# A change to a kernel

A Trainium2 kernel in raw Bass. Each change is traced through the code before it is run; then its result is given, and at the end why.

## The inputs

From the reference program:

~~~python
D_MODEL = 1024
BATCH = 1
SEQ = 1024
DEPTH = 1
HEAD_DIM = 64
SSM_WIDTH = 3 * D_MODEL // 8
FFT_WIDTH = D_MODEL // 4
ATT_WIDTH = D_MODEL - SSM_WIDTH - FFT_WIDTH
SSM_GROUP = 16
SSM_GROUPS = SSM_WIDTH // SSM_GROUP
SSM_STATE = 64
FFT_HEADS = FFT_WIDTH // HEAD_DIM
N_Q_HEADS = ATT_WIDTH // HEAD_DIM
N_KV_HEADS = 2
GQA_GROUP = N_Q_HEADS // N_KV_HEADS
KV_WIDTH = N_KV_HEADS * HEAD_DIM
IN_WIDTH = SSM_WIDTH + FFT_WIDTH + ATT_WIDTH + 2 * KV_WIDTH
WINDOW = 128
BLOCK = 128
KV_SPAN = 3 * BLOCK
D_FF = ((8 * D_MODEL // 3 + 255) // 256) * 256
DT_MIN = 1e-3
DT_MAX = 1e-1
RMS_EPS = 1e-6
NEG_INF = -1e30
PLE_DIM = 256
A_Q_HEADS = 8
A_KV_HEADS = 2
A_GROUP = A_Q_HEADS // A_KV_HEADS
A_WINDOW = 128
B_HEADS = 8
B_PATTERNS = ((128, 1), (512, 4), (2048, 16))
N_HEADS_TOTAL = A_Q_HEADS + B_HEADS
A_Q = A_Q_HEADS * HEAD_DIM
A_KV = A_KV_HEADS * HEAD_DIM
B_W = B_HEADS * HEAD_DIM
D_IN = A_Q + 2 * A_KV + 3 * B_W
D_MIX = A_Q + B_W
D_FF_2 = 2816
NUM_BUCKETS = 32
def setup_inputs(seed=0):
    out = dict(first_inputs(seed))
    for name, value in second_inputs(seed + 1).items():
        if name != "x":
            out[name + "_2"] = value
    return out
def setup_inputs(seed=0):
    import zlib
    import numpy as np
    out = dict(_drawn_inputs(seed))
    spreads = {}
    factors = {'b_ada': 2.981,
     'lam_re': 64.0,
     'log_dt': 24.352,
     'conv_b': 8.0,
     'ffn1_post_g_2': 3.534,
     'sinks_2': 8.0,
     'ffn2_pre_g_2': 3.091,
     'ffn2_post_g_2': 4.49,
     'ple_pre_g_2': 23.616,
     'lam_im': 8.0,
     'b_re': 8.0,
     'b_im': 8.0,
     'c_re': 8.0,
     'c_im': 8.0,
     'ple_post_g_2': 3.883}
    for name, (base, spread) in spreads.items():
        noise = np.random.default_rng([zlib.crc32(name.encode()), seed]).standard_normal(out[name].shape)
        drawn = base * np.exp(spread * noise) if base else spread * noise
        out[name] = __import__('jax').numpy.asarray(drawn.astype(out[name].dtype))
    for name, factor in factors.items():
        out[name] = (out[name] * factor).astype(out[name].dtype)
    return out
~~~

## The kernel

This version passes the check below. Parts that the changes do not touch are left out, as marked.

~~~python
from contextlib import ExitStack
import concourse.bass as bass
from concourse import mybir
F32, F32R = mybir.dt.float32, mybir.dt.float32r
ACT, ALU, AX = mybir.ActivationFunctionType, mybir.AluOpType, mybir.AxisListType
P = 128
KB = 1024
SBUF0 = 16512
SEQ, D, HD = 1024, 1024, 64
KT = D // P
TT = SEQ // P
FF = 2816
FT = FF // P
SSM_W, G, GC, NST, GSUB = 384, 24, 16, 64, 4
CH = 8
# ... lines 16 to 18 left out
NBUF = 3
# ... lines 20 to 41 left out
class Chain:
    def __init__(self, e, sem, base=0, passed=None):
        self.e, self.sem, self.base, self.passed, self.n = e, sem, base, passed, 0
    def then(self, ins):
        ins.then_inc(self.sem, 1)
        self.n += 1
        if self.passed:
            wait_alone(self.e, self.sem, self.base + self.n, self.passed)
        else:
            self.e.wait_ge(self.sem, self.base + self.n)
# ... lines 52 to 59 left out
def build(nc, t, out, last=6):
    ctx = ExitStack()
    with ctx:
        def at(name, shape, dt, off):
            return nc.alloc_sbuf_tensor_at(name, shape, dt, offset=SBUF0 + int(off))
        sems = {}
        def S(name):
            if name not in sems:
                sems[name] = ctx.enter_context(nc.semaphore(name))
            return sems[name]
        def dram(name, shape):
            return nc.dram_tensor(name, shape, F32, kind="Internal").ap()
        R1, R2, R3 = 88 * KB, 152 * KB, 200 * KB
# ... lines 73 to 81 left out
        act1 = at("act1", [P, SEQ], F32, R3)
        ident = at("ident", [P, P], F32, R3 + 4096)
        vec = at("vec", [P, 384], F32, R3 + 4608)
        mod = at("mod", [P, 48], F32, R3 + 6144)
        gain1 = at("gain1", [P, 32], F32, R3 + 6336)
# ... lines 87 to 93 left out
        xn = at("xn", [P, TT, D], F32, 0)
# ... lines 95 to 107 left out
        PS = ctx.enter_context(nc.psum_tensor("PS", [P, 8, 512], F32))
        PSr = PS[:].rearrange("p b n -> p (b n)")
# ... lines 110 to 118 left out
        G_GLU = seg("glu", "glu", t["w_glu"][0].rearrange("(k p) n -> p k n", p=P), 1)
# ... lines 120 to 129 left out
        for _ in range(2):
# ... lines 131 to 142 left out
        def load_chunk(e, kind, ap, i, g, b):
            wait_alone(e, S("w_used"), g + 1 - NBUF, S("idc"))
            dst = w_view(b, "cols" if kind == "pair" else kind, "raw")
            for h in range(2):
                if kind == "cols":
                    to, src = dst[:, 4 * h:4 * h + 4, :], ap[:, 4 * h:4 * h + 4, ds(i * 256, 256)]
                elif kind == "pair":
                    to, src = dst[:, :, h * P:h * P + P], ap[:, :, ds(i * P + h * FF, P)]
                elif kind == "rows":
                    to, src = dst[:, h, :], ap[ds(i, 1), :, h, :].rearrange("o p n -> p (o n)")
                else:
                    to, src = (dst[:, 0:2, :], ap[:, 0:2, :]) if h == 0 else (dst[:, 2, :], ap[:, 2, :])
# ... lines 155 to 161 left out
        def stream_split(e, first, end):
            def body(i, j, turn, g0, n, both=True):
                b = (g0 + j) % NBUF
                if both:
                    wait_alone(e, S(f"w_loaded{b}"), turn * 32 + 32 * ((g0 + j) // NBUF + 1), S("idc"))
                    e.tensor_copy(w_hi[b][:, 0:n], w_raw[b][:, 0:n]).then_inc(S("w_hi"), 1)
                wait_alone(e, S("w_hi"), i + (g0 + 1), S("idc"))
                e.tensor_tensor(w_lo[b][:, 0:n], w_raw[b][:, 0:n], w_hi[b][:, 0:n].bitcast(F32), ALU.subtract)\
                 .then_inc(S("w_split"), 1)
            end = min(end, g_end)
            if first <= G_DFT < end:
                stream_split(e, first, G_DFT)
                repeat(e, min(end, G_GLU) - G_DFT, NBUF, lambda i, j, turn: body(i, j, turn, G_DFT, 2048, False))
                first = min(end, G_GLU)
            if first <= G_GLU < end:
                stream_split(e, first, G_GLU)
                body(0, 0, 0, G_GLU, 3 * SSM_W)
                first = G_GLU + 1
            if first < end:
                repeat(e, end - first, NBUF, lambda i, j, turn: body(i, j, turn, first, 2048))
        rows_of = vector_rows(t)
        VC, r0 = {}, 0
        for name, ap in rows_of:
# ... lines 185 to 206 stand in the diff
            n = 0
            for name, ap in rows_of:
                r, done = VC[name], 0
                while done < ap.shape[0]:
                    k = min(ap.shape[0] - done, P - (r + done) % P)
                    e.dma_start(vrow[(r + done) % P:(r + done) % P + k, (r + done) // P, :],
                                ap[done:done + k, :]).then_inc(S("vr_ld"), 16)
                    done += k
                    n += 1
# ... lines 216 to 242 stand in the diff
                e.dma_start(sx[1][:, h * NST:(h + 1) * NST], t["lam_im"][0].rearrange("d g p -> (d g) p"))\
                 .then_inc(S("sp_ld"), 16)
            e.dma_start(ldt[:, 0:1], t["log_dt"][0].rearrange("d (g o) -> (d g) o", o=1)).then_inc(S("sp_ld"), 16)
# ... lines 246 to 308 stand in the diff
            e.wait_ge(S("sp_dt"), 1)
            ts = lambda o, i, s0, s1, *ops: ch.then(e.tensor_scalar(o, i, s0, s1, *ops))
            tt = lambda o, a, b, op: ch.then(e.tensor_tensor(o, a, b, op))
# ... lines 312 to 374 left out
            for k in range(2, CH + 1):
                r1, i1, r, i = pw[:, PR + 1, :], pw[:, PI + 1, :], pw[:, PR + k - 1, :], pw[:, PI + k - 1, :]
                tt(U, r, r1, ALU.mult)
                tt(V, i, i1, ALU.mult)
                tt(pw[:, PR + k, :], U, V, ALU.subtract)
                tt(U, r, i1, ALU.mult)
# ... lines 381 to 418 stand in the diff
        def prep_act_end(e):
            e.wait_ge(S("gr"), 1)
            e.dma_start(grow.rearrange("a (r c) -> (a r) c", c=P), gr16[:]).then_inc(S("gr_st"), 16)
        POST = [(post_m, grow[0], None, False), (post_f, grow[1], None, False),
# ... lines 423 to 438 left out
        def post_load_act(e, p):
            b, g, bias, _ = POST[p]
            src = t["x"][0] if p == 0 else xs
# ... lines 442 to 448 left out
        def post_sq_act(e, p, T):
            b, _, bias, half = POST[p]
            if bias is None:
                wait_rows(e, p, T)
                src = ys(T)
            else:
                e.wait_ge(S("n_y"), (p // 4) * 8 + T + 1)
                src = b.y[:]
# ... lines 457 to 461 left out
        def post_dve(e, p, T):
            b, _, bias, _ = POST[p]
            e.wait_ge(S("x_ld"), 16 * n_loads(p))
            src = ys(T)
            if bias is not None:
                if bias == "gate":
                    e.wait_ge(S("gs"), T + 1)
                    wait_rows(e, p, T)
                    e.tensor_tensor(b.y[:], src, gs[:, T % 4, :], ALU.mult).then_inc(S("n_y"), 1)
                else:
                    wait_rows(e, p, T)
                    e.tensor_tensor(b.y[:], src, b.bias[:], ALU.add).then_inc(S("n_y"), 1)
                src = b.y[:]
# ... lines 475 to 480 left out
            e.tensor_tensor(b.x[:, T, :], b.x[:, T, :], b.tmp[:], ALU.add).then_inc(S("n_x"), 1)
# ... lines 482 to 484 left out
            e.dma_start(dst[T * P:(T + 1) * P, :], POST[p][0].x[:, T, :]).then_inc(S("x_st"), 16)
        def norm_rows(n):
# ... lines 487 to 493 stand in the diff
            e.activation(act1[:], norm_rows(n)[:, T, :], ACT.Square, accum_out=stat[:, 3, T:T + 1]).then_inc(S("m_sq"), 1)
            e.wait_ge(S("m_sq"), n * 8 + T + 1)
            e.activation(stat[:, 4, T:T + 1], stat[:, 3, T:T + 1], ACT.Sqrt, bias=epsc[:, 0:1], scale=1.0 / D)\
# ... lines 497 to 500 left out
        def norm_scale_act(e, n, T):
            e.wait_ge(S("m_r"), n * 8 + T + 1)
            e.activation(xn[:, T, :], norm_rows(n)[:, T, :], ACT.Copy, scale=stat[:, 5, T:T + 1]).then_inc(S("m_xn"), 1)
        def norm_scale_dve(e, n, T):
            if n == 0:
                e.wait_ge(S("m_sq"), T + 1)
            e.tensor_scalar(xn[:, T, :], norm_rows(n)[:, T, :], stat[:, 5, T:T + 1], None, ALU.mult).then_inc(S("m_xd"), 1)
        def norm0_rows_dve(e):
            for T in range(TT):
                norm_r_dve(e, 0, T)
            e.wait_ge(S("m_r"), TT)
            for T in range(1, TT, 2):
                norm_scale_dve(e, 0, T)
        def norm_pe(e, n):
            for hf in range(2):
# ... lines 516 to 519 left out
                for k in range(KT):
                    q = n * 16 + hf * KT + k
                    if hf or k >= 4:
                        e.wait_ge(S("ht_f"), q - 3)
                        if n > 1:
                            e.wait_ge(S("ht_lo"), q - 3)
                    for i in range(4):
                        mm = e.transpose(PS[:, k % 4, i * P:(i + 1) * P], xn[:, hf * 4 + i, k * P:(k + 1) * P], ident[:])
                    mm.then_inc(S("ht_t"), 1)
# ... lines 529 to 535 stand in the diff
                if n > 1:
                    if q == 0:
# ... lines 538 to 542 left out
                wait(e, S("ht_lo"), n * 16 + q - 1)
# ... lines 544 to 558 left out
                e.tensor_tensor(h_lo[o], fold[q % 2][:], h_hi[o].bitcast(F32), ALU.subtract).then_inc(S("ht_lo"), 1)
# ... lines 560 to 604 left out
        def split_a(e, p, grp, m, j0, act):
            s0 = DN_S[p] + grp * 11
            b = (s0 + j0) % 3
            src = aT[:].rearrange("p (m k) n -> p m k n", k=2)[:, ds(m, 1), :, grp * 512:(grp + 1) * 512]\
# ... lines 609 to 734 left out
        def up_dve(e, f):
            def chunk(i, j, turn):
# ... lines 737 to 739 left out
                if f:
                    e.wait_ge(S("f_act"), i + (2 * FT + 1 + FT * (f - 1)))
                    e.tensor_tensor(a, act1[:], val, ALU.mult).then_inc(S("f_out"), 1)
# ... lines 743 to 751 left out
                e.wait_ge(S("f_gelu"), i + 1)
                e.wait_ge(S("f_tap"), i * 4 + 4)
# ... lines 754 to 767 stand in the diff
        Z2 += [(7 + c, "v", 0, 256, 4 * h, 4, P + 256 * c) for c in range(2) for h in range(2)]
        ZS = [(Z1, G_Z1), (Z2, G_Z2)]
# ... lines 770 to 790 stand in the diff
                e.wait_ge(S("z_lo"), z_count(z, w + 1, "qkv") + (len(Z_TO_DRAM[0]) if z else 0))
        def z_all_freed(e, z):
            for w in range(len(ZS[z][0]) - 4, len(ZS[z][0])):
                z_freed(e, z, w)
# ... lines 795 to 801 stand in the diff
                e.wait_ge(S("w_split"), g + 1)
                if w >= 4:
# ... lines 804 to 810 stand in the diff
                                   k == 0, k == KT - 1)
# ... lines 812 to 818 stand in the diff
                mm.then_inc(S("w_used") if end else S("z_rdy"), 1)
        def z_wait(e, z, c, end, inner):
            if end:
                e.wait_ge(S("w_used"), ZS[z][1] + c + 1)
            else:
                e.wait_ge(S("z_rdy"), inner + 1)
        def z_bias(z, kind, to):
            return 0.0 if z == 0 or kind == "v" else vcol("b_in", to if to < 5 else to + 1)
        def z_store(e, q, kind, to, width, t0, nt):
            e.wait_ge(S("z_lo"), q + 1)
            for st, dq, dv in ((zh, qkd[0], vd[0]), (zl, qkd[1], vd[1])):
# ... lines 830 to 832 left out
                else:
                    e.dma_start(dq[to * P:(to + 1) * P, :], st[q % 2][:].bitcast(F32)).then_inc(S(f"z_st{q % 2}"), 16)
        def z_act(e, z):
            if z:
                e.dma_start(vbias[:, 0:P], t["b_in_2"][0, 640:768].partition_broadcast(P)).then_inc(S("vb_ld"), 16)
                e.dma_start(vbias[:, P:640], t["b_in_2"][0, 1792:2304].partition_broadcast(P)).then_inc(S("vb_ld"), 16)
# ... lines 839 to 851 stand in the diff
                else:
                    wait(e, S(f"z_st{q % 2}"), 32 * (q // 2))
                    e.activation(zh[q % 2][:], src, ACT.Identity, bias=z_bias(z, kind, to)).then_inc(S("z_hi"), 1)
                    if due:
                        z_store(e, *due)
                    due = (q, kind, to, width, t0, nt)
            z_store(e, *due)
        def z_dve(e, z):
# ... lines 860 to 868 stand in the diff
                    e.wait_ge(S("z_lo"), q)
                    e.tensor_tensor(zv[:].rearrange("p (t n) -> p t n", t=nt), src.rearrange("p (t n) -> p t n", t=nt),
                                    vbias[:, to:to + width].unsqueeze(1).to_broadcast([P, nt, width]), ALU.add)\
                     .then_inc(S("z_vs"), 1)
                    e.wait_ge(S("z_hi"), q + 1)
                    e.tensor_tensor(zl[q % 2][:], zv[:], hi, ALU.subtract).then_inc(S("z_lo"), 1)
# ... lines 875 to 882 left out
        bd = at("bd", [P, 2, 2, P], F32, 62 * KB)
# ... lines 884 to 889 stand in the diff
            e.wait_ge(S("ff_ld"), 32)
# ... lines 891 to 904 left out
            for kt in range(TT):
# ... lines 906 to 909 left out
                for a in range(2):
                    for c in range(2):
                        cs = slice(c * P, (c + 1) * P)
                        mm = three(e, [PS[:, 2 * a + h, :] for h in range(2)], (fp_hi[:, kt, a, cs], fp_lo[:, kt, a, cs]),
# ... lines 914 to 919 stand in the diff
            e.wait_ge(S("w_hi"), g)
            e.activation(w_hi[g % NBUF][:], w_raw[g % NBUF][:], ACT.Copy).then_inc(S("w_hi"), 1)
        def fft_act(e):
# ... lines 923 to 926 left out
            for a in range(2):
                for c in range(2):
                    for h in range(2):
                        r = slice(h * HD, (h + 1) * HD)
                        e.activation(bd[r, a, c, h * HD:(h + 1) * HD], PS[r, 0, (a * 2 + c) * HD:(a * 2 + c + 1) * HD],
                                     ACT.Copy, scale=1.0 / 256).then_inc(S("ff_bd"), 1)
            for T in range(TT):
# ... lines 934 to 936 left out
                e.activation(fp_hi[:, T, :, :].rearrange("p a n -> p (a n)"), PS[:, 4 + T % 4, :], ACT.Copy).then_inc(S("ff_hi"), 1)
# ... lines 938 to 940 left out
            e.activation(y_hi[:, 3:5, :].rearrange("p a n -> p (a n)"), PSr[:, 0:2 * SEQ], ACT.Copy).then_inc(S("ff_y"), 1)
        def fft_dve(e):
            e.memset(bd[:], 0.0).then_inc(S("ff_bd"), 1)
            for T in range(TT):
# ... lines 945 to 953 stand in the diff
        ug = at("ug", [P, GSUB, CH, GC], F32, 24 * KB)
# ... lines 955 to 974 left out
        st4 = lambda q, n, d, g0: stn[:].rearrange("p q (d g) -> p q d g", d=2)[:, q:q + n, d, ds(g0, GSUB)]
        def ssm_turns(e, body):
            body(0, 0, 0)
# ... lines 978 to 983 stand in the diff
                wait(e, S("ss_ut"), i)
                e.activation(ug[:].rearrange("p g t c -> p t g c"),
                             u_nat[:].rearrange("p t (g c) -> p t g c", c=GC)[:, :, ds(g0, GSUB), :], ACT.Copy)\
# ... lines 987 to 992 left out
                e.activation(uT[:].rearrange("p g n -> p (g n)"), PS[:, 0, :], ACT.Copy).then_inc(S("ss_uc"), 1)
# ... lines 994 to 1005 left out
            for m in range(3):
                for h in range(2):
                    q = m * 2 + h
                    e.wait_ge(S("ss_yt"), q + 1)
                    src = PS[:, q % 2, :].rearrange("p (t n) -> p n t", t=4)
# ... lines 1011 to 1024 left out
        def ssm_sp(e):
            def turn_(i, j, turn):
# ... lines 1027 to 1029 left out
                wait_alone(e, S("ss_y"), i, S("idc"))
                for s in range(CH):
                    e.dma_start(mm_[s * GC:(s + 1) * GC, :, :],
                                kpd.rearrange("g c n -> c g n")[:, :, (7 - s) * GC:(7 - s) * GC + P]).then_inc(S("km"), 16)
                wait_alone(e, S("km"), i * 128 + 128, S("idc"))
            ssm_turns(e, turn_)
        def ssm_g(e, ch, d, g0, tmp):
# ... lines 1037 to 1039 left out
            b1, b2 = (bb[k][:].rearrange("p (d g) c -> p d g c", d=2)[:, d, ds(g0, GSUB), :]
                      .unsqueeze(2).to_broadcast([P, GSUB, CH, GC]) for k in range(2))
            g4 = [gs_[:, k, d].rearrange("p g (t c) -> p g t c", c=GC) for k in range(2)]
            for k, (x0, x1, op) in enumerate((((r, b1), (m, b2), ALU.add), ((m, b1), (r, b2), ALU.subtract))):
                for y, (a, b) in enumerate((x0, x1)):
                    ch.then(e.tensor_tensor(tmp[y][:, :, 0:CH, :], a, b, ALU.mult))
                ch.then(e.tensor_tensor(g4[k], tmp[0][:, :, 0:CH, :], tmp[1][:, :, 0:CH, :], op))
        def ssm_pool(e):
            e.wait_ge(S("ff_y2"), 1)
            one = Chain(e, S("ss_rf"))
            one.then(e.tensor_copy(rf[:, 0, 0, :], stn[:, C8, :]))
            one.then(e.tensor_copy(rf[:, 1, 0, :], stn[:, S8, :]))
            for k in range(6):
                c, s = rf[:, 0, k, :], rf[:, 1, k, :]
# ... lines 1054 to 1058 left out
            def turn_(i, j, turn):
                g0 = i * GSUB
                ch = Chain(e, S("ssp"), i * NPL, S("idc"))
                wait_alone(e, S("ss_gp"), i * 2, S("idc"))
                ssm_g(e, ch, 0, g0, gt)
                wait_alone(e, S("ssd"), (i - 1) * ND + 1, S("idc"))
# ... lines 1065 to 1256 left out
        sk = at("sk", [P, 14], F32, R3 + 7328)
# ... lines 1258 to 1340 left out
        def att_pe(e, s, a):
# ... lines 1342 to 1346 left out
            def scores(m):
                d, b, k0, k1, _ = s.units[m]
# ... lines 1349 to 1405 left out
        def att_act(e, s, a):
            n, g_, p_ = s.h0 * TT, s.h0 * 2, s.h0
            def exps(m):
                _, _, k0, k1, _ = s.units[m]
# ... lines 1410 to 1413 left out
            def high(m):
                _, b, _, _, chunks = s.units[m]
                _, kb0, _ = s.group(m // 4)
# ... lines 1417 to 1453 left out
        def att_dve(e, s, a):
            n, g_ = s.h0 * TT, s.h0 * 2
            e.wait_ge(S("sk_ld"), 32)
            def score(m):
                d, b, k0, k1, _ = s.units[m]
# ... lines 1459 to 1468 left out
            def low_(m):
                _, b, _, _, chunks = s.units[m]
                _, kb0, _ = s.group(m // 4)
# ... lines 1472 to 1514 left out
        nsk = at("nsk", [P, 14], F32, R3 + 6720)
# ... lines 1516 to 1558 left out
        with nc.Block() as block:
            @block.sync
            def _(e):
# ... lines 1562 to 1571 left out
                stream_load(e, G_PLE[0] + NBUF, g_end)
                e.wait_ge(S("x_st"), 16 * TT * last)
# ... lines 1574 to 1580 stand in the diff
                stream_split(e, G_OUT1[0] + 2, G_OUT2[0] + 2)
                att_pool(e, att_ab, mem_ab)
                stream_split(e, G_OUT2[0] + 2, g_end)
            @block.tensor
            def _(e):
# ... lines 1586 to 1606 left out
                if last > 5:
                    norm_pe(e, 5)
# ... lines 1609 to 1626 stand in the diff
                out_act(e, 0)
                for f, p in ((0, 1), (1, 2)):
                    if last > p:
# ... lines 1630 to 1638 left out
                if last > 5:
                    ple_act(e)
            @block.vector
# ... lines 1642 to 1647 stand in the diff
                att_dve(e, att_bi, mem_bi)
                out_dve(e, 0)
# ... lines 1650 to 1704 left out
~~~

## The check

Each version is built for the chip and then run in the instruction-level simulator with its race detector on. The run must end, and the outputs must be finite and agree with the reference within bounds. A version can fail by a data race, a semaphore race, a deadlock, NaN or inf, wrong values, a read of memory that it has not written, or a refusal by the build. The simulator fills memory that was never written with NaN and refuses most reads of bytes that still belong to an earlier tile.

## Change 1, to the kernel above

~~~diff
--- before.py
+++ after.py
@@ -185,22 +185,24 @@
             VC[name] = r0
             r0 += ap.shape[0]
         NV = r0
-        vrow = at("vrow", [P, 3, P], F32, R1)
-        ada = [at(f"ada{b}", [P, 4, D], F32, 32 * KB + b * 16 * KB) for b in range(2)]
-        cz = at("cz", [P, KT, 6, 6], F32, R1 + 2 * KB)
-        mod6 = at("mod6", [6, D], F32, R1 + 4 * KB)
+        vrow = at("vrow", [P, 3, P], F32, 50 * KB)
+        ada = [at(f"ada{i}", [P, D], F32, R1 + i * 4 * KB) for i in range(16)]
+        acc = [at(f"acc{i}", [P, D], F32, 32 * KB + i * 4 * KB) for i in range(2)]
+        lw = [act1, at("lw1", [P, D], F32, 84 * KB)]
+        lacc = at("lacc", [P, D], F32, 28 * KB)
+        cst = at("cst", [P, 8], F32, R3 + 6784)
+        sgn, ones = cst[:, 0:2], cst[:, 2:3]
         NQ = 23
         WR, WI, RHO, C8, S8, PR, PI, PRD, PID = 0, 1, 2, 3, 4, 5, 14, 23, 32
-        pw = at("pw", [2 * G, NQ, P], F32, R1 + 28 * KB)
-        sx = [at(f"sx{i}", [2 * G, P], F32, R1 + 40 * KB + i * 512) for i in range(20)]
-        ldt = at("ldt", [2 * G, 2], F32, R1 + 51 * KB)
-        crow = [at(f"crow{i}", [P, 3, P], F32, R1 + 52 * KB + i * 1536) for i in range(2)]
-        braw = [at(f"braw{i}", [P, 2, G, GC], F32, R1 + 55 * KB + i * 3 * KB) for i in range(2)]
+        pw = at("pw", [2 * G, NQ, P], F32, 32 * KB)
+        sx = [at(f"sx{i}", [2 * G, P], F32, 64 * KB + i * 512) for i in range(15)]
+        ldt = at("ldt", [2 * G, 2], F32, 50 * KB + 1536)
+        crow = [at(f"crow{i}", [P, 3, P], F32, 60 * KB + i * 1536) for i in range(2)]
+        braw = [at(f"braw{i}", [P, 2, G, GC], F32, 44 * KB + i * 3 * KB) for i in range(2)]
         stn = at("stn", [P, 41, 2 * G], F32, 64 * KB)
         bb = [at(f"bb{i}", [P, 2 * G, GC], F32, 72 * KB + i * 3 * KB) for i in range(2)]
         cc = [at(f"cc{i}", [P, SSM_W], F32, 78 * KB + i * 1536) for i in range(2)]
-        sgn = at("sgn", [P, 2], F32, 81 * KB)
-        btmp = [at(f"btmp{i}", [P, 2 * G, GC], F32, R1 + 40 * KB + i * 3 * KB) for i in range(2)]
+        btmp = at("btmp", [P, 2 * G, GC], F32, 81 * KB)
         gcol = lambda i: gain1[:, i:i + 1]
         vcol = lambda name, i: vec[:, VC[name] + i:VC[name] + i + 1]
         def rows_dma(e):
@@ -216,27 +218,22 @@
             return n
         def prep_sp(e):
             n = rows_dma(e)
+            w = t["w_ada"][0].rearrange("(k p) n -> k p n", p=P)
+            for i in range(16):
+                v, k = (1, 0)[i // 8], i % 8
+                e.dma_start(ada[i][:], w[k, :, v * D:(v + 1) * D]).then_inc(S(f"ada_ld{i // 4}"), 16)
             stream_load(e, 0, NBUF)
-            w = t["w_ada"][0].rearrange("(h k p) n -> h p k n", p=P, h=2)
-            for c in range(12):
-                if c >= 2:
-                    e.wait_ge(S("ada_mm"), c - 1)
-                for k in range(4):
-                    e.dma_start(ada[c % 2][:, k, :], w[c % 2, :, k, (c // 2) * D:(c // 2 + 1) * D])\
-                     .then_inc(S(f"ada_ld{c % 2}"), 16)
-                if c == 1:
-                    e.dma_start(xn[:], t["x"][0].rearrange("(t p) n -> p t n", p=P)).then_inc(S("x0_ld"), 16)
             return n
         N_VR = sum(-(-(VC[n] % P + ap.shape[0]) // P) for n, ap in rows_of)
         def prep_pool(e):
             ch = Chain(e, S("idc"))
             ch.then(e.memset(ident[:], 0.0))
+            ch.then(e.memset(ones, 1.0))
             for r, v in ((slice(0, NST), 1.0), (slice(NST, P), -1.0)):
                 ch.then(e.memset(sgn[r, 0:1], v))
                 ch.then(e.memset(sgn[r, 1:2], -v))
             ch.then(e.affine_select(out=ident[:], in_=ident[:], compare_op=ALU.not_equal, fill=1.0, base=0,
                                     pattern=[[-1, P]], channel_multiplier=1))
-        def prep_act(e):
             for h in range(2):
                 e.dma_start(sx[0][:, h * NST:(h + 1) * NST], t["lam_re"][0].rearrange("d g p -> (d g) p"))\
                  .then_inc(S("sp_ld"), 16)
@@ -246,63 +243,105 @@
             cr, ci = (t[n][0].rearrange("g c p -> (g c) p").rearrange("(m r) p -> r m p", r=P) for n in ("c_re", "c_im"))
             for k, pair in enumerate(((cr, ci), (ci, cr))):
                 for h in range(2):
-                    e.dma_start(crow[k][:, :, h * NST:(h + 1) * NST], pair[h]).then_inc(S("sp_ld"), 16)
+                    e.dma_start(crow[k][:, :, h * NST:(h + 1) * NST], pair[h]).then_inc(S("c_ld"), 16)
             for k, pair in enumerate((("b_re", "b_im"), ("b_im", "b_re"))):
                 for h in range(2):
                     for d in range(2):
                         e.dma_start(braw[k][h * NST:(h + 1) * NST, d, :, :],
-                                    t[pair[h]][0, d].rearrange("g p c -> p g c")).then_inc(S("sp_ld"), 16)
+                                    t[pair[h]][0, d].rearrange("g p c -> p g c")).then_inc(S("b_ld"), 16)
+            e.dma_start(sk[:, 0:6], t["sink"][0].partition_broadcast(P)).then_inc(S("sk_ld"), 16)
+            e.dma_start(sk[:, 6:14], t["sinks_2"][0].partition_broadcast(P)).then_inc(S("sk_ld"), 16)
+        def late_load(e, i):
+            v, k = 2 + i // 8, i % 8
+            e.dma_start(lw[i % 2][:], t["w_ada"][0][k * P:(k + 1) * P, v * D:(v + 1) * D]).then_inc(S(f"lw_ld{i % 2}"), 16)
+        def late_pool(e, v):
+            if v == 2:
+                e.wait_ge(S("ht_lo"), 16)
+                late_load(e, 0)
+                late_load(e, 1)
+            else:
+                e.wait_ge(S("mod_mm"), v)
+            for k in range(KT):
+                i = (v - 2) * 8 + k
+                e.wait_ge(S(f"lw_ld{i % 2}"), 16 * (i // 2 + 1))
+                if k == 0:
+                    e.tensor_scalar(lacc[:], lw[i % 2][:], vcol("c", k), None, ALU.mult).then_inc(S("lacc"), 1)
+                else:
+                    e.tensor_scalar(lw[i % 2][:], lw[i % 2][:], vcol("c", k), None, ALU.mult).then_inc(S("lw_c"), 1)
+                    e.wait_ge(S("lw_c"), (v - 2) * 7 + k)
+                    e.tensor_tensor(lacc[:], lacc[:], lw[i % 2][:], ALU.add).then_inc(S("lacc"), 1)
+                e.wait_ge(S("lacc"), i + 1)
+                if i + 2 < 32:
+                    late_load(e, i + 2)
+        def prep_act(e):
+            for i in range(4):
+                e.dma_start(xn[:, 2 * i:2 * i + 2, :], t["x"][0].rearrange("(t p) n -> p t n", p=P)[:, 2 * i:2 * i + 2, :])\
+                 .then_inc(S(f"x0_ld{i}"), 16)
+        def prep_exp_act(e):
             e.wait_ge(S("sp_ld"), 16 * N_SP)
             e.activation(ldt[:, 1:2], ldt[:, 0:1], ACT.Exp).then_inc(S("sp_dt"), 1)
-        N_SP = 5 + 4 + 8
+        N_SP = 5
+        def mod_pe(e, src, out):
+            for n in range(KT):
+                mm = e.matmul(out[:, n:n + 1], src[:, n * P:(n + 1) * P], ones, start=True, stop=True)
+            mm.then_inc(S("mod_mm"), 1)
         def prep_pe(e):
             e.wait_ge(S("vr_ld"), 16 * N_VR)
-            e.wait_ge(S("idc"), 6)
+            e.wait_ge(S("idc"), 7)
             for m in range(3):
                 k = min(P, NV - m * P)
-                mm = e.transpose(PS[:, 0, m * P:m * P + k], vrow[0:k, m, :], ident[0:k, 0:k])
+                mm = e.transpose(PS[:, 6, m * P:m * P + k], vrow[0:k, m, :], ident[0:k, 0:k])
             mm.then_inc(S("vc_t"), 1)
-            for c in range(12):
-                e.wait_ge(S("cz"), 7)
-                e.wait_ge(S(f"ada_ld{c % 2}"), 64 * (c // 2 + 1))
-                for k in range(4):
-                    for h in range(2):
-                        mm = e.matmul(PS[0:6, 6 + h, :], cz[:, (c % 2) * 4 + k, c // 2, :], ada[c % 2][:, k, h * 512:(h + 1) * 512],
-                                      start=c == 0 and k == 0, stop=c == 11 and k == 3)
-                mm.then_inc(S("ada_mm"), 1)
-                if c == 3:
-                    e.wait_ge(S("sp_ld"), 16 * N_SP)
-                    for i in range(2):
-                        for m in range(3):
-                            mm = e.transpose(PS[:, 4 + i, m * P:(m + 1) * P], crow[i][:, m, :], ident[:])
-                    mm.then_inc(S("c_t"), 1)
-            e.wait_ge(S("pw"), 1)
-            e.wait_ge(S("cc"), 2)
-            for q in range(NQ):
-                mm = e.transpose(PS[:, 2 + q // 10, (q % 10) * 48:(q % 10) * 48 + 48], pw[:, q, :], ident[0:48, 0:48])
-            mm.then_inc(S("pw_t"), 1)
-            e.wait_ge(S("md6"), 1)
+            e.wait_ge(S("c_ld"), 64)
+            for i in range(2):
+                for m in range(3):
+                    mm = e.transpose(PS[:, 4 + i, m * P:(m + 1) * P], crow[i][:, m, :], ident[:])
+            mm.then_inc(S("c_t"), 1)
+            for i in range(2):
+                e.wait_ge(S("ada_c"), 8 * i + 8)
+                mod_pe(e, acc[i], PS[:, 7, i * 8:i * 8 + 8])
+        def gates_pe(e):
+            e.wait_ge(S("gain"), 4)
+            e.transpose(PS[0:16, 5, 0:P], gain1[:, 16:32], ident[:]).then_inc(S("gr_t"), 1)
+        def ada_dve(e, i):
             for k in range(KT):
-                mm = e.transpose(PS[:, 1, k * 6:(k + 1) * 6], mod6[:, k * P:(k + 1) * P], ident[0:6, 0:6])
-            mm.then_inc(S("md_t"), 1)
-            e.wait_ge(S("mod"), 5)
-            e.transpose(PS[0:16, 5, 0:P], gain1[:, 16:32], ident[:]).then_inc(S("gr_t"), 1)
+                if k % 4 == 0:
+                    e.wait_ge(S(f"ada_ld{i * 2 + k // 4}"), 64)
+                if k == 0:
+                    e.tensor_scalar(acc[i][:], ada[i * 8][:], vcol("c", 0), None, ALU.mult).then_inc(S("ada_c"), 1)
+                else:
+                    e.wait_ge(S("ada_c"), 8 * i + k)
+                    e.scalar_tensor_tensor(acc[i][:], ada[i * 8 + k][:], vcol("c", k), acc[i][:], ALU.mult, ALU.add)\
+                     .then_inc(S("ada_c"), 1)
+        def mod_dve(e, n, v, src):
+            e.wait_ge(S("mod_mm"), n)
+            e.tensor_tensor(mod[:, v * 8:v * 8 + 8], src, vec[:, VC["b_ada"] + v * 8:VC["b_ada"] + v * 8 + 8], ALU.add)\
+             .then_inc(S("mod_v"), 1)
+        def gain_pre_dve(e, i, v, g):
+            e.scalar_tensor_tensor(gain1[:, i * 8:i * 8 + 8], mod[:, v * 8:v * 8 + 8], 1.0,
+                                   vec[:, VC[g]:VC[g] + 8], ALU.add, ALU.mult).then_inc(S("gain"), 1)
         def prep_dve(e):
             for i in range(2):
                 e.memset(junk[:, i:i + 1], 0.0).then_inc(S("f_out"), 1)
-            e.wait_ge(S("sk_ld"), 32)
-            e.tensor_scalar(nsk[:], sk[:], -1.0, None, ALU.mult).then_inc(S("nsk"), 1)
             e.wait_ge(S("f_out"), 2)
             e.memset(epsc[:, 0:1], EPS).then_inc(S("eps"), 1)
             e.memset(epsc[:, 1:2], 4 * EPS).then_inc(S("eps"), 1)
             e.wait_ge(S("vc_t"), 1)
-            e.tensor_copy(vec[:, 0:NV], PS[:, 0, 0:NV]).then_inc(S("vc"), 1)
-            e.wait_ge(S("idc"), 6)
-            e.memset(cz[:], 0.0).then_inc(S("cz"), 1)
-            e.wait_ge(S("cz"), 1)
+            e.tensor_copy(vec[:, 0:NV], PS[:, 6, 0:NV]).then_inc(S("vc"), 1)
             e.wait_ge(S("vc"), 1)
-            for v in range(6):
-                e.tensor_copy(cz[:, :, v, v], vec[:, VC["c"]:VC["c"] + KT]).then_inc(S("cz"), 1)
+            ada_dve(e, 0)
+            norm0_rows_dve(e)
+            e.wait_ge(S("c_t"), 1)
+            e.tensor_scalar(cc[0][:], PS[:, 4, 0:SSM_W], sgn[:, 0:1], None, ALU.mult).then_inc(S("cc"), 1)
+            e.tensor_scalar(cc[1][:], PS[:, 5, 0:SSM_W], -1.0, None, ALU.mult).then_inc(S("cc"), 1)
+            ada_dve(e, 1)
+            for i, v in ((0, 1), (1, 0)):
+                mod_dve(e, i + 1, v, PS[:, 7, i * 8:i * 8 + 8])
+            e.wait_ge(S("mod_v"), 2)
+            gain_pre_dve(e, 0, 1, "g_pre_mix")
+        def chain_dve(e):
+            e.wait_ge(S("sk_ld"), 32)
+            e.tensor_scalar(nsk[:], sk[:], -1.0, None, ALU.mult).then_inc(S("nsk"), 1)
             ch = Chain(e, S("spd"))
             lre, lim = sx[0][:], sx[1][:]
             X, TH, Q, Y, A, B, W2, T0, T1, M = (sx[i][:] for i in range(2, 12))
@@ -381,38 +420,37 @@
                 tt(V, i, r1, ALU.mult)
                 tt(pw[:, PI + k, :], U, V, ALU.add)
             e.memset(junk[:, 0:1], 0.0).then_inc(S("pw"), 1)
-            e.wait_ge(S("c_t"), 1)
-            e.tensor_scalar(cc[0][:], PS[:, 4, 0:SSM_W], sgn[:, 0:1], None, ALU.mult).then_inc(S("cc"), 1)
-            e.tensor_scalar(cc[1][:], PS[:, 5, 0:SSM_W], -1.0, None, ALU.mult).then_inc(S("cc"), 1)
+        def pw_dve(e, half, src):
+            e.wait_ge(S("pw_t"), half + 1)
+            for b in range(2) if half == 0 else range(1):
+                q = 20 * half + 10 * b
+                k = min(10, NQ - q)
+                e.tensor_copy(stn[:, q:q + k, :], src[:, 512 * b:512 * b + 48 * k].rearrange("p (q n) -> p q n", n=48))\
+                 .then_inc(S("pw_ev"), 1)
+        def tables_dve(e):
+            ch = Chain(e, S("spb"))
+            tt = lambda o, a, b, op: ch.then(e.tensor_tensor(o, a, b, op))
+            e.wait_ge(S("pw_ev"), 3)
+            e.wait_ge(S("b_ld"), 128)
             ch.then(e.tensor_scalar(braw[1][:], braw[1][:], sgn[:, 1:2], None, ALU.mult))
-            e.wait_ge(S("pw_t"), 1)
-            for b in range(3):
-                k = min(10, NQ - 10 * b)
-                ch.then(e.tensor_copy(stn[:, 10 * b:10 * b + k, :], PS[:, 2 + b, 0:48 * k].rearrange("p (q n) -> p q n", n=48)))
             for k in range(CH + 1):
                 ch.then(e.tensor_copy(stn[:, PRD + k, :], stn[:, PR + CH - k, :]))
                 ch.then(e.tensor_copy(stn[:, PID + k, :], stn[:, PI + CH - k, :]))
             wr, wi = (stn[:, q, :].unsqueeze(2).to_broadcast([P, 2 * G, GC]) for q in (WR, WI))
             b1, b2 = (braw[i][:].rearrange("p d g c -> p (d g) c") for i in range(2))
-            tt(btmp[0][:], b1, wr, ALU.mult)
-            tt(btmp[1][:], b2, wi, ALU.mult)
-            tt(bb[0][:], btmp[0][:], btmp[1][:], ALU.add)
-            tt(btmp[0][:], b2, wr, ALU.mult)
-            tt(btmp[1][:], b1, wi, ALU.mult)
-            tt(bb[1][:], btmp[0][:], btmp[1][:], ALU.subtract)
-            norm0_rows_dve(e)
-            e.wait_ge(S("ada_mm"), 12)
-            e.tensor_copy(mod6[:], PSr[0:6, 3072:4096]).then_inc(S("md6"), 1)
-            e.wait_ge(S("md_t"), 1)
-            e.tensor_tensor(mod[:].rearrange("p (v k) -> p k v", v=6), PS[:, 1, 0:48].rearrange("p (k v) -> p k v", v=6),
-                            vec[:, VC["b_ada"]:VC["b_ada"] + 48].rearrange("p (v k) -> p k v", v=6), ALU.add).then_inc(S("mod"), 1)
-            e.wait_ge(S("mod"), 1)
-            for i, (v, g) in enumerate(((1, "g_pre_mix"), (4, "g_pre_ffn"))):
-                e.scalar_tensor_tensor(gain1[:, i * 8:i * 8 + 8], mod[:, v * 8:v * 8 + 8], 1.0,
-                                       vec[:, VC[g]:VC[g] + 8], ALU.add, ALU.mult).then_inc(S("mod"), 1)
+            tt(bb[0][:], b1, wr, ALU.mult)
+            tt(btmp[:], b2, wi, ALU.mult)
+            tt(bb[0][:], bb[0][:], btmp[:], ALU.add)
+            tt(bb[1][:], b2, wr, ALU.mult)
+            tt(btmp[:], b1, wi, ALU.mult)
+            tt(bb[1][:], bb[1][:], btmp[:], ALU.subtract)
+        def gates_dve(e):
+            mod_dve(e, 6, 5, PS[:, 4, 0:8])
+            e.wait_ge(S("mod_v"), 6)
+            gain_pre_dve(e, 1, 4, "g_pre_ffn")
             for i, (v, g) in enumerate(((2, "g_post_mix"), (5, "g_post_ffn"))):
                 e.tensor_tensor(gain1[:, 16 + i * 8:24 + i * 8], mod[:, v * 8:v * 8 + 8], vec[:, VC[g]:VC[g] + 8],
-                                ALU.mult).then_inc(S("mod"), 1)
+                                ALU.mult).then_inc(S("gain"), 1)
             e.wait_ge(S("gr_t"), 1)
             e.tensor_copy(gr16[:], PS[0:16, 5, 0:P]).then_inc(S("gr"), 1)
         gr16 = at("gr16", [16, P], F32, R3 + 6816)
@@ -487,7 +525,7 @@
             return xn if n == 0 else POST[n - 1][0].x
         def norm_sq_act(e, n, T):
             if n == 0:
-                e.wait_ge(S("x0_ld"), 16)
+                e.wait_ge(S(f"x0_ld{T // 2}"), 16)
                 e.wait_ge(S("eps"), 2)
             else:
                 e.wait_ge(S("n_x"), (n - 1) * 8 + T + 1)
@@ -529,7 +567,7 @@
         def norm_out_act(e, n):
             g, s = NORM[n]
             if n == 0:
-                e.wait_ge(S("mod"), 5)
+                e.wait_ge(S("gain"), 1)
             for q in range(16):
                 k = q % KT
                 e.wait_ge(S("ht_t"), n * 16 + q + 1)
@@ -754,14 +792,17 @@
                 e.tensor_tensor(a, act1[:], a, ALU.mult).then_inc(S("f_out"), 1)
             repeat(e, FT, 6, chunk)
         u_nat = at("u_nat", [P, CH, SSM_W], F32, 32 * KB)
-        fT = at("fT", [P, 2, SEQ], F32, 44 * KB)
+        fT = at("fT", [P, 2, SEQ], F32, 52 * KB)
         zh = [at(f"zh{i}", [P, SEQ], F32R, i * 4 * KB) for i in range(2)]
         zl = [at(f"zl{i}", [P, SEQ], F32R, 8 * KB + i * 4 * KB) for i in range(2)]
         zv = at("zv", [P, SEQ], F32, 16 * KB)
         vbias = at("vbias", [P, 640], F32, 60 * KB)
-        Z1 = [(0, "u", 0, 256, 0, 4, 0), (0, "u", 0, 256, 4, 4, 0), (1, "u", 0, P, 0, 8, 256), (1, "f", P, P, 0, 0, 0),
-              (2, "f", 0, P, 0, 0, 1), (2, "q", P, P, 0, 0, 0), (3, "q", 0, P, 0, 0, 1), (3, "q", P, P, 0, 0, 2),
-              (4, "k", 0, P, 0, 0, 3), (4, "v", P, P, 0, 8, 0)]
+        Z1 = [(0, "u", 0, P, 0, 0, 0), (0, "u", P, P, 0, 0, 1), (1, "u", 0, P, 0, 0, 2), (1, "f", P, P, 0, 0, 0),
+              (2, "f", 0, P, 0, 0, 1), (2, "q", P, P, 0, 0, 0), (3, "q", 0, P, 0, 0, 1), (3, "m", 0, P, 0, 0, 2),
+              (3, "q", P, P, 0, 0, 2), (4, "p", 0, P, 0, 0, 0), (4, "k", 0, P, 0, 0, 3), (4, "m", 0, P, 0, 0, 3),
+              (4, "p", 0, P, 0, 0, 1), (4, "t", 0, P, 0, 8, 0), (4, "t", 0, P, 0, 8, 1), (4, "v", P, P, 0, 8, 0),
+              (4, "t", 0, P, 0, 8, 2), (4, "m", 0, P, 0, 0, 4)]
+        u_tr = at("u_tr", [P, 3, SEQ], F32, 16 * KB)
         Z2 = [(0, "q", 0, P, 0, 0, 0), (0, "q", P, P, 0, 0, 1), (1, "q", 0, P, 0, 0, 2), (1, "q", P, P, 0, 0, 3),
               (2, "k", 0, P, 0, 0, 4), (2, "v", P, P, 0, 8, 0)]
         Z2 += [(3 + r // 2, "q" if r < 4 else "k", r % 2 * P, P, 0, 0, 5 + r) for r in range(8)]
@@ -770,21 +811,25 @@
         Z_TO_DRAM = [[w for w, s in enumerate(slots) if s[1] in "qkv"] for slots, _ in ZS]
         def z_slots(z):
             slots, _ = ZS[z]
-            inner, kept = 0, 0
-            if z:
-                inner = sum(1 for w, s in enumerate(Z1) if not (w + 1 == len(Z1) or Z1[w + 1][0] != s[0]))
-                kept = len(Z_TO_DRAM[0])
+            own = [[w for w, s in enumerate(slots_) if s[1] not in "mp"] for slots_, _ in ZS]
+            last = lambda k, w: max(x for x in own[k] if ZS[k][0][x][0] == ZS[k][0][w][0]) == w
+            inner = sum(not last(k, w) for k in range(z) for w in own[k])
+            kept = sum(len(Z_TO_DRAM[k]) for k in range(z))
             for w, s in enumerate(slots):
-                end = w + 1 == len(slots) or slots[w + 1][0] != s[0]
+                end = s[1] not in "mp" and last(z, w)
                 yield w, s, end, inner, kept
-                inner += not end
+                inner += s[1] not in "mp" and not end
                 kept += s[1] in "qkv"
         def z_count(z, w, kinds):
             return sum(1 for k, s in enumerate(ZS[z][0]) if k < w and s[1] in kinds)
         def z_freed(e, z, w):
             kind = ZS[z][0][w][1]
-            if kind in "uf":
-                e.wait_ge(S("z_uf"), z_count(z, w + 1, "uf"))
+            if kind in "uft":
+                e.wait_ge(S("z_uf"), z_count(z, w + 1, "uft"))
+            elif kind == "m":
+                e.wait_ge(S("mod_v"), 2 + z_count(z, w + 1, "m"))
+            elif kind == "p":
+                e.wait_ge(S("pw_ev"), z_count(z, w + 1, "p") + 1)
             elif z and kind == "v":
                 e.wait_ge(S("z_vs"), z_count(z, w + 1, "v"))
             else:
@@ -795,7 +840,7 @@
         def z_pe(e, z):
             slots, g0 = ZS[z]
             e.wait_ge(S("ht_lo"), 16 * (1 if z == 0 else 4))
-            for w, (c, kind, c0, width, t0, nt, _), end, _, _ in z_slots(z):
+            for w, (c, kind, c0, width, t0, nt, to), end, _, _ in z_slots(z):
                 g = g0 + c
                 b = g % NBUF
                 o = w % 4 * SEQ
@@ -804,7 +849,22 @@
                     z_freed(e, z, w - 4)
                 wh, wl = w_view(b, "cols", "hi"), w_view(b, "cols", "lo")
                 cs = slice(c0, c0 + width)
-                if nt == 0:
+                if kind == "t":
+                    e.wait_ge(S("z_uf"), to + 1)
+                    for T in range(CH):
+                        mm = e.transpose(PSr[:, o + T * P:o + (T + 1) * P], u_tr[:, to, T::CH], ident[:])
+                elif kind == "m":
+                    e.wait_ge(S("lacc"), 8 * (to - 1))
+                    mod_pe(e, lacc, PSr[:, o:o + 8])
+                    continue
+                elif kind == "p":
+                    e.wait_ge(S("pw"), 1)
+                    for i in range(20 if to == 0 else NQ - 20):
+                        mm = e.transpose(PSr[:, o + i // 10 * 512 + i % 10 * 48:o + i // 10 * 512 + i % 10 * 48 + 48],
+                                         pw[:, 20 * to + i, :], ident[0:48, 0:48])
+                    mm.then_inc(S("pw_t"), 1)
+                    continue
+                elif nt == 0:
                     for k in range(KT):
                         mm = three(e, [PSr[:, o + h * 512:o + h * 512 + 512] for h in range(2)], (wh[:, k, cs], wl[:, k, cs]),
                                    [(h_hi[:, k, h * 512:(h + 1) * 512], h_lo[:, k, h * 512:(h + 1) * 512]) for h in range(2)],
@@ -812,7 +872,7 @@
                 else:
                     for i in range(nt):
                         T = t0 + i
-                        pos = slice(T, SEQ, CH) if kind == "u" else slice(T * P, (T + 1) * P)
+                        pos = slice(T * P, (T + 1) * P)
                         for k in range(KT):
                             mm = three(e, [PSr[:, o + i * width:o + (i + 1) * width]], (h_hi[:, k, pos], h_lo[:, k, pos]),
                                        [(wh[:, k, cs], wl[:, k, cs])], k == 0, k == KT - 1)
@@ -839,13 +899,17 @@
             due = None
             for w, (c, kind, c0, width, t0, nt, to), end, inner, q in z_slots(z):
                 src = PSr[:, w % 4 * SEQ:(w % 4 + 1) * SEQ]
+                if kind in "mp":
+                    continue
                 if z and kind == "v":
                     e.wait_ge(S("z_vs"), z_count(z, w + 1, "v"))
                     src = zv[:]
                 else:
                     z_wait(e, z, c, end, inner)
                 if kind == "u":
-                    e.activation(u_nat[:, t0:t0 + nt, to:to + width], src.rearrange("p (t n) -> p t n", t=nt), ACT.Copy)\
+                    e.activation(u_tr[:, to, :], src, ACT.Copy).then_inc(S("z_uf"), 1)
+                elif kind == "t":
+                    e.activation(u_nat[:, :, to * P:(to + 1) * P], src.rearrange("p (t n) -> p t n", t=nt), ACT.Copy)\
                      .then_inc(S("z_uf"), 1)
                 elif kind == "f":
                     e.activation(fT[:, to, :], src, ACT.Copy).then_inc(S("z_uf"), 1)
@@ -860,9 +924,13 @@
             if z:
                 e.wait_ge(S("vb_ld"), 32)
             for w, (c, kind, c0, width, t0, nt, to), end, inner, q in z_slots(z):
+                src = PSr[:, w % 4 * SEQ:(w % 4 + 1) * SEQ]
+                if kind == "m":
+                    mod_dve(e, to + 1, to, src[:, 0:8])
+                if kind == "p":
+                    pw_dve(e, to, src)
                 if kind not in "qkv":
                     continue
-                src = PSr[:, w % 4 * SEQ:(w % 4 + 1) * SEQ]
                 hi = zh[q % 2][:].bitcast(F32)
                 if z and kind == "v":
                     z_wait(e, z, c, end, inner)
@@ -884,6 +952,7 @@
         fp_hi = at("fp_hi", [P, TT, 2, 2 * P], F32R, R1 + 16 * KB)
         fp_lo = at("fp_lo", [P, TT, 2, 2 * P], F32R, R1 + 48 * KB)
         def fft_loads(e):
+            e.wait_ge(S("c_t"), 1)
             e.dma_start(cd[:], t["dft_head"]).then_inc(S("ff_ld"), 16)
             e.dma_start(wf[:], t["w_fft"][0].rearrange("(a h) d e -> (h d) a e", h=2)).then_inc(S("ff_ld"), 16)
         def fft_pe(e):
@@ -914,6 +983,9 @@
                                    [(wh[:, c, h * 512:(h + 1) * 512], wl[:, c, h * 512:(h + 1) * 512]) for h in range(2)],
                                    kt == 0 and c == 0, kt == TT - 1 and c == 1)
                 mm.then_inc(S("w_used"), 1)
+            e.wait_ge(S("lacc"), 32)
+            mod_pe(e, lacc, PS[:, 4, 0:8])
+            gates_pe(e)
         def dft_high(e, kt):
             g = G_DFT + kt
             e.wait_ge(S(f"w_loaded{g % NBUF}"), 32 * (g // NBUF + 1))
@@ -945,9 +1017,11 @@
                 e.wait_ge(S("ff_hi"), T + 1)
                 e.tensor_tensor(fp_lo[:, T, :, :].rearrange("p a n -> p (a n)"), PS[:, 4 + T % 4, :],
                                 fp_hi[:, T, :, :].rearrange("p a n -> p (a n)").bitcast(F32), ALU.subtract).then_inc(S("ff_lo"), 1)
+            tables_dve(e)
             e.wait_ge(S("ff_y"), 1)
             e.tensor_tensor(y_lo[:, 3:5, :].rearrange("p a n -> p (a n)"), PSr[:, 0:2 * SEQ],
                             y_hi[:, 3:5, :].rearrange("p a n -> p (a n)").bitcast(F32), ALU.subtract).then_inc(S("ff_y2"), 1)
+            gates_dve(e)
         q1 = GSUB * P
         y_nat = at("y_nat", [P, CH, SSM_W], F32, 0)
         yT = at("yT", [P, 3, SEQ], F32, 12 * KB)
@@ -978,6 +1052,7 @@
             body(1, 1, 0)
             repeat(e, TURNS - 2, 2, lambda i, j, turn: body(i + 2, j, turn))
         def ssm_act(e):
+            e.wait_ge(S("ff_y2"), 1)
             e.dma_start(drow[:], t["d_skip"][0].partition_broadcast(P)).then_inc(S("ss_ld"), 16)
             def turn_(i, j, turn):
                 g0 = i * GSUB
@@ -1574,7 +1649,14 @@
             @block.gpsimd
             def _(e):
                 prep_pool(e)
-                stream_split(e, 0, G_GLU)
+                stream_split(e, 0, NBUF)
+                late_pool(e, 2)
+                stream_split(e, 3, 4)
+                late_pool(e, 3)
+                stream_split(e, 4, 5)
+                late_pool(e, 4)
+                late_pool(e, 5)
+                stream_split(e, 5, G_GLU)
                 ssm_pool(e)
                 stream_split(e, G_GLU, G_OUT1[0] + 2)
                 att_pool(e, att_bi, mem_bi)
@@ -1609,18 +1691,17 @@
                     ple_pe(e)
             @block.scalar
             def _(e):
-                e.dma_start(sk[:, 0:6], t["sink"][0].partition_broadcast(P)).then_inc(S("sk_ld"), 16)
-                e.dma_start(sk[:, 6:14], t["sinks_2"][0].partition_broadcast(P)).then_inc(S("sk_ld"), 16)
                 prep_act(e)
                 for T in range(TT):
                     norm_sq_act(e, 0, T)
                 for T in range(0, TT, 2):
                     norm_scale_act(e, 0, T)
-                prep_act_end(e)
+                prep_exp_act(e)
                 norm_out_act(e, 0)
                 fft_loads(e)
                 z_act(e, 0)
                 fft_act(e)
+                prep_act_end(e)
                 ssm_act(e)
                 e.wait_ge(S("sk_ld"), 32)
                 att_act(e, att_bi, mem_bi)
@@ -1642,6 +1723,7 @@
             def _(e):
                 prep_dve(e)
                 norm_out_dve(e, 0)
+                chain_dve(e)
                 z_dve(e, 0)
                 fft_dve(e)
                 ssm_dve(e)
~~~

### Trace

1. Hunks in order.
 - Layout: `vrow`, `ada` (16 tiles), `acc`, `lw`, `lacc`, `cst`, `pw`, `sx`, `crow`, `braw`, `btmp` move or are new.
 - `prep_sp`: `ada_ld0..3` for 16 loads. `prep_pool`: `ones`, `idc` reaches 7, loads on `sp_ld`, `c_ld`, `b_ld`, `sk_ld`.
 - `late_load`/`late_pool`: `lw_ld0/1`, `lw_c`, `lacc`. `prep_act`: `x0_ld0..3`.
 - `mod_pe`, `prep_pe`, `gates_pe`: banks 4 to 7, `mod_mm`. `ada_dve`, `mod_dve`, `prep_dve`, `chain_dve`, `pw_dve`, `tables_dve`, `gates_dve`: `ada_c`, `mod_v`, `gain`, `pw_ev`, `spb`.
 - Z1: 18 slots with kinds `m`, `p`, `t`; `u_tr`; `fT` to 52 KB; slot counters change.
 - FFT gets `c_t`, tables and gates; `ssm_act` waits `ff_y2`; the engine blocks are reordered.

2. Early SBUF, KB: `acc` 32-40, `pw` 32-43.5, `braw` 44-50, `vrow` 50-51.5, `ldt` from 51.5, `fT` 52-60, `crow` 60-63, `sx` 64-71.5, `stn` 64-71.7, `bb` 72-78, `cc` 78-81, `btmp` 81-84, `lw1` 84-88, `ada` 88-152. `cst` takes 32 bytes from R3+6784 and ends at 6816, exactly where `gr16` starts. `nsk` ends at 6776. No collision there.

3. Does `pw` overwrite `acc` too early? `chain_dve` follows `mod_dve`, which waited `mod_mm` 2, after PE read both. `stn` over `sx`: `pw_dve` waits `pw_t`, and `pw_t` follows `pw`, the end of the chain. `u_nat` (32-44) over `pw`: ACT writes it after slot 13, and PE took both `p` slots (9 and 12) earlier. `bd` at 62 over `crow`: DVE already waited `c_t`. `fft_loads` now waits `c_t`. All are ordered. Whether omitted chain lines use `sx[15]` or higher is not printed; the printed ones reach 11.

4. DMA counts. `N_SP` = 2+2+1 = 5. `c_ld`: 4 loads, 64. `b_ld`: 8 loads, 128. Each `ada_ld`: 4 loads, 64. Each `x0_ld`: one load, T//2 picks it. Each wait asks for its semaphore's full total, so partial increments of several DMAs cannot meet it; the Trainium skill's "DMA: Bandwidth & Descriptors" warns about exactly those intermediate values. `idc`: 1+1+4+1 = 7, matching the wait.

5. `ada_dve`: i=0 reads `ada[0..7]` (v=1), i=1 reads `ada[8..15]` (v=0). k=0 sets, k=1 waits `ada_c` 1, k=7 waits 7; i=1 waits 9 to 15. Loads put v=1 first. `mod_pe` computes `acc[:, block].T @ ones`, the partition sum, a [128,1] column per block; operands are SBUF F32, output is PSUM F32. The value is the matrix-vector product. `norm_out_act` waits `gain` 1, after `mod_v` 2, so the shift v=0 is present and `ada` is free before `h` could reuse it.

6. PSUM in the prologue. `vec` in bank 6, C in 4 and 5, mod in bank 7. PE writes columns 0:8 after `ada_c` 8, then 8:16 after `ada_c` 16. DVE reads 0:8 after `mod_mm` 1, with both `ada_dve` calls behind it. Can the read meet PE's second group? `mod_mm` 1 is long met when DVE arrives, and PE's second group starts on `ada_c` 16 from DVE's preceding instruction. The bytes are disjoint, but bank 7 is the same and no semaphore orders the pair. The skill's "PSUM — Partial Sum Buffer" says disjoint columns still collide if simultaneous. In time, DVE's eight-element read is its next instruction and waits for nothing; PE must see the increment, load weights and push a column through the array before writing. A real overlap is narrow, yet it is not excluded by an edge. This remains open as a risk.

7. Late loads. v=2 waits `ht_lo` 16, so `xn` (under `lacc`, 28-32) and `act1` are finished. i=0 waits `lw_ld0` 16, i=1 `lw_ld1` 16, i=2 `lw_ld0` 32. `lw_c` waits: v=2,k=7 gives 7; v=3,k=1 gives 8; v=5,k=7 gives 28. Refill i+2 goes out after `lacc` i+1, so its buffer has been read. v=3 overwrites `lacc` after `mod_mm` 3.

8. Deadlock by hand. PE slot 7 (`m`, to=2) needs `w_split` 4 and `lacc` 8: Pool did chunks 0-2, late 2, chunk 3. Late 3 needs `mod_mm` 3, from slot 7. Slot 9 needs `w_split` 5: chunk 4 follows late 3. Slot 11 needs `lacc` 16, given by late 3; late 4 needs `mod_mm` 4, from slot 11. Slot 17 needs `lacc` 24, given by late 4; late 5 needs `mod_mm` 5. Chunk 4's load needs `w_used` 2, given by slot 3. DFT splits come after late 5, and no `z_pe` wait needs them. `stream_split(5, G_GLU)` recurses to an empty range, then starts the DFT. No cycle.

9. Slot counters. Last own slots: chunk 0 w=1, 1 w=3, 2 w=5, 3 w=8, 4 w=16. `z_rdy` comes from w=0,2,4,6,10,13,14,15, eight; z=1 starts with `inner` 8. `m` and `p` continue without touching it. Freed: w=7 asks `mod_v` 3; w=9 asks `pw_ev` 2 (two copies); w=12 asks 3; w=3 asks `z_uf` 4; w=13 asks `z_uf` 6, which its own copy gives. `p` writes 20 matrices over two banks, 10x48 = 480 columns each, then 3. These agree.

10. `t`: waits `z_uf` to+1; ACT's first three increments are `u_tr` 0, 1, 2. `u_tr[:, to, T::CH]` is 128 positions 8p+T; transposed it lands in `u_nat[p, T, to*128:]`, the old `slice(T, SEQ, CH)` layout. `u_tr` 16-28 lies below `lacc` and above `zl`. `w_used` for chunk 4 comes after `k` and `v` were read.

11. Gates. `fft_pe` waits `lacc` 32 and writes bank 4, while DVE and ACT read banks 0-3. `mod_dve(6, 5)` supplies `mod_v` 6; `gain` becomes 4; PE transposes to bank 5; `gr` frees ACT. ACT reaches `prep_act_end` after all `ff_y`, so DVE is not blocked. `tables_dve` waits `pw_ev` 3 and ends before `ff_y2`, which Pool waits. Does Pool overwrite `lacc` while PE reads it? `ff_y2` does not follow `mod_mm` 6, but the addresses of `gt` and `rf` stand in left-out lines; no overlap is printed.

12. Weighing: counts, cycles and printed byte ranges close. The riskiest access is DVE's read of bank 7, columns 0:8, beside PE's write of 8:16. The bytes are disjoint and the read is issued first in practice, so a pass is the likelier forecast, with a bank conflict the main alternative.

Verdict before the run: it passes the check (chance of passing: 66 in 100).

### Result

The version failed with a data race.

~~~text
PsumBankConflict: PSUM bank conflict (core 0): PE WRITE(PS) and the earlier DVE READ(PS) both use PSUM bank 7, partitions 0-31, and nothing orders them: the earlier instruction is DVE instruction #36 and engine PE is only synchronized with DVE instructions through #35.
Prior Instruction I-17792 : DVE TensorTensor wait:S[mod_mm]>=1 out=[dt.float32@mod_61_set+8:[[48, 128], [1, 8]]] in=[dt.float32@PS_set+3584:[[4096, 128], [1, 8]], dt.float32@vec_60_set+192:[[384, 128], [1, 8]]] op=AluOpType.add  update:S[mod_v]++1
Current Instruction I-2722 :  PE Matmult wait:S[ada_c]>=16 out=[dt.float32@PS_set+3592:[[4096, 128], [1, 1]]] in=[dt.float32@cst_109_set+2:[[8, 128], [1, 1]], dt.float32@acc1_106_set:[[1024, 128], [1, 128]]] start_tensor_calc=True stop_tensor_calc=True tile_size=(128, 128) tile_position=(0, 0) 
~~~

## Trying a fix

Step 6 left this pair open. DVE #36, waiting on `mod_mm` 1, reads bank 7 columns 0:8; PE, synchronized through #35 by `ada_c` 16, writes column 8. Separate banks suffice: bank 6, whose last reader fills `vec` before `ada_c` 1, can hold the second group.

~~~diff
--- before.py
+++ after.py
@@ -300,5 +300,5 @@
             for i in range(2):
                 e.wait_ge(S("ada_c"), 8 * i + 8)
-                mod_pe(e, acc[i], PS[:, 7, i * 8:i * 8 + 8])
+                mod_pe(e, acc[i], PS[:, 7 - i, 0:8])
         def gates_pe(e):
             e.wait_ge(S("gain"), 4)
@@ -337,5 +337,5 @@
             ada_dve(e, 1)
             for i, v in ((0, 1), (1, 0)):
-                mod_dve(e, i + 1, v, PS[:, 7, i * 8:i * 8 + 8])
+                mod_dve(e, i + 1, v, PS[:, 7 - i, 0:8])
             e.wait_ge(S("mod_v"), 2)
             gain_pre_dve(e, 0, 1, "g_pre_mix")
~~~

DVE reads bank 7 while PE may write only bank 6. Its later bank 6 read waits `mod_mm` 2, and `z_pe` reuses both banks only after `ht_lo` 16, which follows `prep_dve`. No count or SBUF address changes. The remaining risk is a fault hidden behind this early stop: `ssm_pool` waits `ff_y2` but not the last read of `lacc`, and the addresses of `gt` and `rf` are left out. A pass is likelier than not. Chance of passing: 72 in 100.

The patched version failed with a data race.

~~~text
RaceCondition: Single-core race (core 0)
WRITE(rft_173) without proper synchronization with prior op READ(lacc_108) which is PE instruction #1003, but this WRITE is only synchronized with PE instructions through #996.
Prior Instruction I-3784 :  PE Matmult out=[dt.float32@PS_set+2054:[[4096, 128], [1, 1]]] in=[dt.float32@cst_109_set+2:[[8, 128], [1, 1]], dt.float32@lacc_108_set+768:[[1024, 128], [1, 128]]] start_tensor_calc=True stop_tensor_calc=True tile_size=(128, 128) tile_position=(0, 0) 
Current Instruction I-1555 :  PL TensorTensor wait:S[ss_rf]>=2 out=[dt.float32@rft_173_set:[[96, 128], [1, 48]]] in=[dt.float32@rf_172_set+336:[[672, 128], [1, 48]], dt.float32@rf_172_set+336:[[672, 128], [1, 48]]] op=AluOpType.mult  update:S[ss_rf]++1
~~~

### A second try, on top of the first

The bank 7 fault is gone and another one that it hid now shows. Pool writes `rft`, over bytes of `lacc` that PE #1003 reads at element 768, which is n = 6 of the eight matmuls of the last `mod_pe` in `fft_pe`. Pool knows PE only through #996, because `ssm_pool` starts on `ff_y2`; DVE raises that before `gates_dve` waits for this product. The change placed `lacc` at 28 KB and put its last reader after the DFT, without an edge to Pool. ACT is held by `gr`, which follows `mod_mm` 6, and DVE waits for 6 itself. Pool needs the same edge: `mod_mm` reads 2 after the prologue, 5 after the three `m` slots and 6 after the eighth matmul. A wait at the head of `ssm_pool` covers every write there.

~~~diff
--- before.py
+++ after.py
@@ -1122,4 +1122,5 @@
         def ssm_pool(e):
             e.wait_ge(S("ff_y2"), 1)
+            e.wait_ge(S("mod_mm"), 6)
             one = Chain(e, S("ss_rf"))
             one.then(e.tensor_copy(rf[:, 0, 0, :], stn[:, C8, :]))
~~~

The eighth matmul carries `mod_mm` 6 and comes after #1003, so every Pool write in `ssm_pool` follows the last read of `lacc`. The wait makes no cycle: PE needs `lacc` 32 and the DFT splits, which Pool supplies before `ssm_pool`. Six is the final count, so no later increment disturbs it. Remaining risk lies in left-out SSM tiles and the Sync engine's loads, which may overlap other moved buffers. A pass is likely. Chance of passing: 80 in 100.

The patched version passed the check.

The run bears out both patches: bank 6 for the second group, and the wait for `mod_mm` 6 before Pool reuses the bytes of `lacc`. It cures both faults in the simulator; the patched version was not run on a chip. The first try's "PE may write only bank 6" is too narrow, since `norm_pe` also writes banks 0 to 3. The wait also holds Pool's two `rf` copies, which raised no message, until the last `mod_pe` has finished.

## Why change 1 failed

Two rules decide the case. Two engines must not use one PSUM bank in the same quadrant at once, whichever bytes they touch; this is from the Trainium skill's "PSUM — Partial Sum Buffer". The kernel before the change copied banks 6 and 7 out only after `ada_mm` 12, when all of those matmuls had finished.

The second rule is for reused SBUF bytes: the new writer needs an edge from the last reader of the old tile, and an edge from another engine that has not yet waited for that reader is none. Before the change no `lacc` existed, and the modulation product was complete before the FFT, so `ff_y2` was enough for `ssm_pool`.

The bank hazard also exists on the chip: by that page a simultaneous read and write raises `PSUM_COLLISION`, and the read mostly returns wrong data. How often this narrow window overlaps was not measured.

The trace in hindsight. Step 6 found the exact pair and wrote that "no semaphore orders the pair". Step 12 then outweighed it with "the read is issued first in practice". That let timing stand in for an edge, although `ada_c` 16 covers DVE only up to the instruction before the read. The verdict should have been that the version fails with a data race.

Step 11 asked a second sound question, whether Pool could overwrite `lacc` while PE reads it, and rightly saw that `ff_y2` does not follow `mod_mm` 6. It then dropped the question because "no overlap is printed", which is a gap in the view and no proof of disjoint bytes. The run with only the bank mended showed the overlap to be real, in `rft`, and the patched version, which adds the wait, passed. An unordered pair with unseen addresses should have lowered the chance, or been counted as a second open risk in step 12.

The counts in steps 4, 5 and 7 to 9 hold on recount.

To carry over. When a change lets two matmul groups share a PSUM bank and quadrant and another engine reads the first, find the semaphore edge that orders that read against the second group's write, or give the groups separate banks. Disjoint columns and a likely issue order do not replace it. When a change adds a tile over bytes that are reused, or moves a tile's last read later, find the edge from that read to the next writer of its bytes, and keep the risk open where the addresses are not shown.
